# A change to a kernel

A Trainium2 kernel in Tile. Each change is traced through the code before it is run; then its result is given, and at the end why.

## The inputs

From the reference program:

~~~python
D_MODEL = 1024
BATCH = 1
SEQ = 512
DEPTH = 2
N_MIXERS = 2
BLOCK_Q = 128
EPS = 1e-6
FOX_HEADS = 16
FOX_HEAD_DIM = D_MODEL // FOX_HEADS
FOX_IN = 3 * D_MODEL + FOX_HEADS
FORGET_BIAS_INIT = 3.0
MLA_HEADS = 16
MLA_Q_RANK = 384
MLA_KV_RANK = 256
MLA_NOPE_DIM = 64
MLA_ROPE_DIM = 32
MLA_V_DIM = 64
MLA_QK_DIM = MLA_NOPE_DIM + MLA_ROPE_DIM
MLA_IN = MLA_Q_RANK + MLA_KV_RANK + MLA_ROPE_DIM
ROPE_THETA = 10000.0
N_GROUPS = 4
EXPERTS_PER_GROUP = 4
N_EXPERTS = N_GROUPS * EXPERTS_PER_GROUP
TOP_K_IN_GROUP = 2
D_EXPERT = 256
N_FOX_LAYERS = (DEPTH + 1) // 2
N_MLA_LAYERS = DEPTH // 2
DEPTH_2 = 1
CHUNK = 64
MIX_WIDTH = D_MODEL
CONV_WIDTH = MIX_WIDTH // 2
CONV_KSIZE = 31
RW_WIDTH = MIX_WIDTH - CONV_WIDTH
RW_HEAD_DIM = 64
RW_HEADS = RW_WIDTH // RW_HEAD_DIM
LORA_W = 64
LORA_A = 64
LORA_G = 128
RW_PROJ = 3 * RW_WIDTH + LORA_W + LORA_A + LORA_G
IN_PROJ = 2 * CONV_WIDTH + RW_PROJ
PEER_HEADS = 8
PEER_NKEYS = 128
PEER_TOPK = 16
PEER_QDIM = 256
LN_EPS = 1e-5
def setup_inputs(seed=0):
    out = dict(first_inputs(seed))
    for name, value in second_inputs(seed + 1).items():
        if name != "x":
            out[name + "_2"] = value
    return out
def setup_inputs(seed=0):
    import zlib
    import numpy as np
    out = dict(_drawn_inputs(seed))
    spreads = {}
    factors = {'b_ada': 3.082,
     'mix_norm': 7.409,
     'ffn_norm': 3.352,
     'fox_q_norm': 7.809,
     'fox_k_norm': 8.0,
     'mla_q_lat_norm': 8.0,
     'mla_kv_lat_norm': 8.0,
     'mla_q_norm': 8.0,
     'mla_k_norm': 8.0,
     'moe_b_grp': 8.0,
     'moe_b_rt': 8.0,
     'cond_b_2': 5.15,
     'conv_b_2': 8.0,
     'conv_ln_g_2': 55.103,
     'conv_ln_b_2': 200.0,
     'rw_w2_2': 38.852,
     'rw_a0_2': 8.0,
     'rw_kk_2': 61.047,
     'rw_ka_2': 35.507,
     'rw_rk_2': 4.498,
     'rw_lnx_g_2': 64.0,
     'rw_lnx_b_2': 200.0,
     'ln1_b_2': 2.804,
     'ln2_b_2': 2.781}
    for name, (base, spread) in spreads.items():
        noise = np.random.default_rng([zlib.crc32(name.encode()), seed]).standard_normal(out[name].shape)
        drawn = base * np.exp(spread * noise) if base else spread * noise
        out[name] = __import__('jax').numpy.asarray(drawn.astype(out[name].dtype))
    for name, factor in factors.items():
        out[name] = (out[name] * factor).astype(out[name].dtype)
    return out
~~~

## The kernel

This version passes the check below. Parts that the changes do not touch are left out, as marked.

~~~python
import contextlib
import functools
import concourse.bass as bass
import concourse.tile as tile
from concourse import mybir
from concourse.masks import make_identity
F32 = mybir.dt.float32
F32R = mybir.dt.float32r
BF16 = mybir.dt.bfloat16
I32 = mybir.dt.int32
U32 = mybir.dt.uint32
AF = mybir.ActivationFunctionType
OP = mybir.AluOpType
AX = mybir.AxisListType
PSUM = bass.MemoryType.PSUM
NEG = -1.0e30
CAP = 104
T = 512
D = 1024
class Net:
# ... lines 21 to 27 stand in the diff
        self.wp = ec(tc.tile_pool(name="wstream", bufs=1))
        self.xp = ec(tc.tile_pool(name="resid", bufs=1))
        self.sm = ec(tc.tile_pool(name="small", bufs=2))
        self.dram = ec(tc.tile_pool(name="dram", bufs=1, space=bass.MemoryType.DRAM))
        self.ps_acc = ec(tc.tile_pool(name="ps_acc", bufs=1, space=PSUM))
        self.ps = None
        self.consts()
    def psum(self, tag, bufs, shape=(128, 512), name=None):
        pool = self.ps_acc if tag == "acc" else self.ps
        return pool.tile(list(shape), F32, tag=tag, bufs=bufs, name=name or tag)
    def psum_pool(self, name):
        return self.tc.tile_pool(name=name, bufs=1, space=PSUM, reuse_waits="tile")
    def consts(self):
        nc, cp = self.nc, self.cp
        self.ident = cp.tile([128, 128], F32, name="ident")
        make_identity(nc, self.ident)
        self.ident_b = cp.tile([128, 128], BF16, name="ident_b")
        nc.vector.tensor_copy(self.ident_b, self.ident)
# ... lines 46 to 53 left out
        self.before = cp.tile([128, 128], BF16, name="before")
        nc.gpsimd.affine_select(self.before, self.ones_b, pattern=[[1, 128]], base=0, channel_multiplier=-1,
                                compare_op=OP.is_gt, fill=0.0)
# ... lines 57 to 62 left out
        self.tok = cp.tile([128, 2, 4, 2], F32, name="tok")
        for k in range(2):
            for j, base in enumerate((0, k * T - (1 << 20))):
                nc.gpsimd.iota(self.tok[:, k, :, j], pattern=[[128, 4]], base=base, channel_multiplier=1,
# ... lines 67 to 71 left out
    def wtile(self, tag, dt):
        k = self.turn[tag] = self.turn.get(tag, 0) + 1
        n = self.extra.get(tag, 0) if self.more else 0
        if n and k % (n + 4) >= 4:
            return self.more.tile([128, 1024], dt, tag=tag + "x", bufs=n, name=tag)
        return self.wp.tile([128, 1024], dt, tag=tag, bufs=4, name=tag)
    def raw(self, src):
        w = src.shape[-1]
        r = self.wtile("wraw", F32)
        self.nc.sync.dma_start(out=r[:, :w], in_=src)
        return r
    def weight(self, src, w=1024, eng=None):
        nc = self.nc
        eng = eng or nc.vector
        r = self.raw(src)
# ... lines 87 to 89 left out
        with self.tc.issue_after(hold) if hold else contextlib.nullcontext():
            nc.scalar.activation(hi[:, :w], r[:, :w], AF.Copy)
        self.low = eng.tensor_tensor(lo[:, :w], r[:, :w], hi[:, :w].bitcast(F32), op=OP.subtract).ins
        return hi, lo
    def mm3(self, out, l, r, start, stop):
        mm = self.nc.tensor.matmul
        mm(out=out, lhsT=l[0], rhs=r[0], start=start, stop=False)
        mm(out=out, lhsT=l[0], rhs=r[1], start=False, stop=False)
        mm(out=out, lhsT=l[1], rhs=r[0], start=False, stop=stop)
    def small(self, shape, name, dt=F32, bufs=2):
        return self.sm.tile(list(shape), dt, tag=name, bufs=bufs, name=name)
    def rsqrt(self, x, n, name, bufs=2):
        nc = self.nc
        p = x.shape[0]
# ... lines 104 to 106 left out
        V = nc.vector
        V.tensor_scalar(t, x.bitcast(I32), 1, None, op0=OP.arith_shift_right)
        V.tensor_scalar(y.bitcast(I32), t, -1, 0x5F3759DF, op0=OP.mult, op1=OP.add)
        for _ in range(3):
# ... lines 111 to 128 left out
        ps = self.psum("misc", 1)
# ... lines 130 to 138 left out
        row = self.wp.tile([128, 1024], F32, tag="wraw", bufs=4, name="ada_row")[:, :512]
        nc.scalar.activation(row, ps, AF.Copy)
        pt = self.psum("tr", 2)
# ... lines 142 to 148 left out
    def step(self, n):
        for _ in range(n):
            next(self.aside)
# ... lines 152 to 156 left out
    def col_sum(self, x, n, pool, square, acc=None):
        nc = self.nc
        V = nc.vector
# ... lines 160 to 162 left out
        st = self.psum("misc", 1)
# ... lines 164 to 166 left out
    def chunk_sum(self, x, n, pool, square):
        nc = self.nc
        V = nc.vector
        w = x.shape[-1]
        acc = pool.tile([128, w], F32, tag="n_acc", bufs=2, name="n_acc")
# ... lines 172 to 177 left out
        else:
            for c in range(n):
# ... lines 180 to 185 left out
                last = acc if c else t
# ... lines 187 to 196 left out
    def rms(self, x, pool, acc=None):
        k = x.shape[-1] // 128
        st = self.col_sum(x, 8, pool, True, acc)
# ... lines 200 to 202 left out
    def modulate(self, x, r, a, sh, h, pool):
        nc = self.nc
        n = x.shape[-1]
        rb = self.psum("acc", 2)
# ... lines 207 to 216 left out
        self.nc.vector.scalar_tensor_tensor(a, sc, 1.0, gain, op0=OP.add, op1=OP.mult)
        return a
    def rms_mod(self, x, gain, sc, sh, hp, pool, tiles=((0, 512),)):
# ... lines 220 to 226 left out
    def head(self, prep, o, pt, pool):
        nc = self.nc
        score, vh, vl = prep()
        yield
        pth, ptl = pt
        ps = {}
# ... lines 233 to 244 left out
        def turn(i):
# ... lines 246 to 273 left out
    def heads(self, quart, oT, pool):
        nc = self.nc
        ready, run, pt = [], [], []
        for k in range(1):
            pt.append([pool.tile([128, 13, 128], F32R, name=f"pt{k}{n}") for n in "hl"])
# ... lines 279 to 285 left out
        more = fill()
        while not ready:
            next(more)
        for head in range(16):
            r0 = (head % 2) * 64
            run.append(self.head(ready.pop(0), oT[r0:r0 + 64, head // 2, :], pt[head % len(pt)], pool))
            last = head == 15
# ... lines 293 to 301 left out
    def fox_cum(self, h, keep, pool):
        nc, A = self.nc, self.A
# ... lines 304 to 314 left out
        xf = pool.tile([16, 512], F32, name="f_x")
# ... lines 316 to 319 left out
        nc.scalar.activation(ex, ab, AF.Exp, scale=-1.0)
# ... lines 321 to 323 left out
        nc.vector.scalar_tensor_tensor(lf, xf, 0.0, ln, op0=OP.min, op1=OP.subtract)
        pt = self.psum("tr", 2)
# ... lines 326 to 341 left out
        for r in range(3):
# ... lines 343 to 349 left out
            if r < 2:
                nxt = pool.tile([16, 512], F32, tag="f_r", bufs=2, name="f_r")
# ... lines 352 to 354 left out
    def fox_heads(self, h, cum, oT, pool):
        nc, A = self.nc, self.A
# ... lines 357 to 361 left out
        def quart(quart, ready):
# ... lines 363 to 383 left out
            vh = pool.tile([128, 4, 256], F32R, tag="v_h", bufs=2, name="v_h")
# ... lines 385 to 393 left out
        def prep(quart, hh, qk, vh, vl):
            st = []
# ... lines 396 to 429 left out
        per = 1024 // n
# ... lines 431 to 458 left out
        nc, A = self.nc, self.A
        V = nc.vector
# ... lines 461 to 491 left out
        eng.tensor_tensor(t[0], x1, c, op=OP.mult)
        eng.tensor_tensor(t[1], x2, s, op=OP.mult)
        eng.tensor_tensor(t[2], x1, s, op=OP.mult)
        eng.tensor_tensor(t[3], x2, c, op=OP.mult)
        eng.tensor_tensor(x1, t[0], t[1], op=OP.subtract)
        eng.tensor_tensor(x2, t[2], t[3], op=OP.add)
    def mla(self, h, cs, pool, pre):
        nc, A = self.nc, self.A
        V = nc.vector
# ... lines 501 to 545 left out
        nc, A = self.nc, self.A
        V = nc.vector
# ... lines 548 to 614 left out
        V = self.nc.vector
        m = pool.tile([128, n], F32, name=name + "_m")
        V.tensor_reduce(m, x, axis=AX.X, op=OP.max)
# ... lines 618 to 621 left out
        V.tensor_reduce(f, e, axis=AX.X, op=OP.max)
# ... lines 623 to 625 left out
        nc, A = self.nc, self.A
# ... lines 627 to 633 left out
        V = nc.vector
        wr, br = loads
        keep = self.keep = stack.enter_context(self.pool("e_l", "right"))
# ... lines 637 to 639 left out
        acc = keep.tile([128, 512], F32, name="e_acc")
        pl = self.psum("S", 2)
        pt = self.psum("S", 2)
# ... lines 643 to 664 left out
    def moe_route(self, r, keep, pool):
        nc, A = self.nc, self.A
        V = nc.vector
        _, _, pt, br = self.begun
# ... lines 669 to 674 left out
        ge = pool.tile([128, 4, 4], F32, name="ge")
# ... lines 676 to 678 left out
        V.tensor_reduce(gs, ge, axis=AX.X, op=OP.add)
# ... lines 680 to 685 left out
        V.scalar_tensor_tensor(ig, o1, NEG, ig, op0=OP.mult, op1=OP.add)
        m2, o2 = self.first_max(ig, 4, 4, pool, "e2")
        dm = pool.tile([128, 4], F32, name="dm")
        V.tensor_tensor(dm, m2, m1, op=OP.subtract)
        nc.scalar.activation(dm, dm, AF.Exp)
        den = pool.tile([128, 4], F32, name="den")
        V.scalar_tensor_tensor(den, dm, 1.0, gs, op0=OP.add, op1=OP.mult)
# ... lines 693 to 720 left out
        V.tensor_reduce(pos, mf, axis=AX.X, op=OP.add)
# ... lines 722 to 728 left out
        V = nc.vector
        io = pool.tile([128, CAP], F32, tag="l_io", name=f"io{b}")
        nc.gpsimd.iota(io, pattern=[[1, CAP]], base=CAP * b, channel_multiplier=0, allow_small_or_imprecise_dtypes=True)
        at = pool.tile([128, 8, CAP], F32, tag="l_at", name=f"at{b}")
        V.tensor_tensor(at, io[:, None, :].to_broadcast([128, 8, CAP]), pos[:, :, None].to_broadcast([128, 8, CAP]),
                        op=OP.is_equal)
        ps = self.psum("pv", 1)
# ... lines 736 to 745 left out
    def moe_rows(self, hf, pool, dram, name):
        nc = self.nc
        rows = dram.tile([T, D], F32, name=name)
# ... lines 749 to 760 left out
    def moe_block(self, l, e, lists, rows, y, pool, first=False):
        nc, A = self.nc, self.A
        tok, row, wt = lists[0][:, 0, e:e + 1], lists[0][:, 1, e:e + 1], lists[1][:, e:e + 1]
        V = nc.vector
# ... lines 765 to 779 left out
        pa = self.psum("acc", 2)[:CAP]
# ... lines 781 to 788 left out
        sg = pool.tile([CAP, 256], F32, tag="sg", bufs=2, name="sg")
        nc.scalar.activation(sg, pa[:, :256], AF.Silu)
        hd = pool.tile([CAP, 256], F32, tag="hd", bufs=2, name="hd")
        V.scalar_tensor_tensor(hd, sg, wt, pa[:, 256:], op0=OP.mult, op1=OP.mult)
        yield
        pt = self.psum("tr", 2)
# ... lines 795 to 801 left out
        py = [self.psum("S", 2)[:CAP] for _ in range(2)]
# ... lines 803 to 829 left out
    def moe_layer(self, l, x, gain, mod):
        nc = self.nc
        V = nc.vector
        dram = self.dram
        keep = self.keep
        self.extra = dict(wraw=12, whi=3, wlo=3)
        with self.pool("e_w", "right") as self.more:
            for t in ("wraw", "whi", "wlo"):
                self.turn[t] = 3
            with self.pool("e_h") as p:
                acc, a, _, _ = self.begun
# ... lines 841 to 848 left out
                rows = self.moe_rows(h, p, dram, f"rows{l}")
# ... lines 850 to 872 left out
    def pool(self, name, side=None):
        return self.tc.tile_pool(name=name, bufs=1, reuse_waits="tile", **({"side": side} if side else {}))
# ... lines 875 to 899 left out
    def center(self, x, n, out, pool, eps, t0=0, w=T):
        nc = self.nc
        V = nc.vector
# ... lines 903 to 905 left out
        st = self.col_sum(x[:, 0:n, e], n, pool, False)
# ... lines 907 to 915 left out
        st = self.col_sum(out[:, 0:n, e], n, pool, True)
# ... lines 917 to 919 left out
        rb = self.psum("misc", 1)
        self.bcast_cols(rb, r, k)
        return rb[:, :w]
    def adaln(self, x, sc, sh, xc, h, pool, tiles=((0, 512),)):
        nc = self.nc
        a = self.small([128, 8], "n_a")
        nc.vector.tensor_scalar(a, sc, 1.0, None, op0=OP.add)
        hi, lo = h
        for t0, w in tiles:
            e = slice(t0, t0 + w)
            rb = self.center(x, 8, xc, pool, 1e-5, t0, w)
            for c in range(8):
                nc.vector.scalar_tensor_tensor(xc[:, c, e], xc[:, c, e], a[:, c:c + 1], rb, op0=OP.mult, op1=OP.mult)
                self.spread(xc[:, c, e], sh[:, c:c + 1], hi[:, c, e], lo[:, c, e], c)
    def post_ln(self, x, g, b, pool):
        nc = self.nc
        rb = self.center(x, 8, x, pool, 1e-5)
        for c in range(8):
            nc.vector.scalar_tensor_tensor(x[:, c, :], x[:, c, :], g[:, c:c + 1], rb, op0=OP.mult, op1=OP.mult)
            nc.scalar.activation(x[:, c, :], x[:, c, :], AF.Identity, bias=b[:, c:c + 1])
    def proj_feat(self, src, h, n=T, eng=None):
        w = self.weight(src, eng=eng)
        ps = self.psum("acc", 2)
        for kd in range(8):
            e = slice(kd * 128, (kd + 1) * 128)
            self.mm3(ps[:, :n], (w[0][:, e], w[1][:, e]), (h[0][:, kd, :n], h[1][:, kd, :n]), kd == 0, kd == 7)
        return ps[:, :n]
    def load_cols(self, pool, name):
        a = self.A[name]
        t = pool.tile(list(a.shape), F32, name=name)
        self.nc.scalar.dma_start(out=t, in_=a)
        return t
    def shift_mix(self, ps, mu, om, out):
        nc = self.nc
        nc.scalar.activation(out, ps, AF.Copy, scale=om)
        nc.vector.scalar_tensor_tensor(out[:, 1:], ps[:, :511], mu, out[:, 1:], op0=OP.mult, op1=OP.add)
    def head_rows(self, v, pool):
        nc = self.nc
        pt = self.psum("tr", 2)
        for i in range(4):
            nc.tensor.transpose(pt[:2, i * 128:(i + 1) * 128], v[:, 2 * i:2 * i + 2], self.ident)
        r = pool.tile([2, 512], F32, tag="hrow", bufs=2, name="hrow")
        nc.scalar.activation(r, pt[:2, :], AF.Copy)
        ps = self.psum("misc", 1)
        nc.tensor.matmul(out=ps, lhsT=self.sel2, rhs=r, start=True, stop=True)
        return ps
    def head_sums(self, sq, st):
        for i in range(4):
            self.nc.tensor.matmul(out=st[:, 2 * i:2 * i + 2], lhsT=sq[:, i * 128:(i + 1) * 128], rhs=self.half,
                                  start=True, stop=True)
    def second_consts(self, pool):
# ... lines 971 to 986 left out
        nc.vector.scalar_tensor_tensor(self.cent, self.block1, -1.0 / 64, self.ident, op0=OP.mult, op1=OP.add)
        self.incl = pool.tile([128, 128], F32, name="incl")
        nc.vector.memset(self.incl, 0.0)
        for j in range(4):
            nc.vector.memset(self.incl[32 * j:32 * j + 32, 32 * j:32 * j + 32], 1.0)
        nc.vector.tensor_tensor(self.incl, self.incl, self.tri, op=OP.mult)
        self.mask3 = pool.tile([128, 384], F32, name="mask3")
        self.strict = self.mask3[:, 128:256]
# ... lines 995 to 1026 stand in the diff
        om = pool.tile([128, 14], F32, name="one_mu")
        V.tensor_scalar(om, mu, -1.0, 1.0, op0=OP.mult, op1=OP.add)
        w0 = pool.tile([128, 512], F32, name="rw_w0")
        nc.scalar.dma_start(out=w0, in_=A["rw_w0"].to_broadcast([128, 512]))
        wa = pool.tile([128, 512], F32, name="rw_wa")
        nc.scalar.dma_start(out=wa, in_=A["rw_wa2"])
        a0 = self.load_cols(pool, "rw_a0")
        pkk = self.load_cols(pool, "rw_kk")
        pka = self.load_cols(pool, "rw_ka")
        prk = self.load_cols(pool, "rw_rk")
# ... lines 1037 to 1039 left out
        self.shift_mix(self.proj_feat(A["w_in2"][20], h), mu[:, 12:13], om[:, 12:13], lora)
        nc.scalar.activation(lora[:64, :], lora[:64, :], AF.Tanh)
        sgd = fin.tile([128, 512], F32, name="sgd")
        self.shift_mix(self.proj_feat(A["w_in2"][21], h), mu[:, 13:14], om[:, 13:14], sgd)
        nc.scalar.activation(sgd, sgd, AF.Sigmoid)
        wc = keep.tile([128, 4, 16], F32, name="wc_end")
        ar = keep.tile([128, 4, 4, 2, 128], F32, name="ar")
        be = keep.tile([128, 4, 512], F32, name="be")
        ka = keep.tile([128, 4, 512], F32, name="ka")
        vt = keep.tile([128, 4, 512], F32, name="v_tok")
        bv = fin.tile([128, 4, 512], F32, name="bv")
        cdec = 0.6065306597126334
        by32 = lambda x: x.rearrange("p (g a b) -> p g a b", g=4, b=32)
# ... lines 1053 to 1059 stand in the diff
                nc.tensor.matmul(out=ps[:, i * 128:(i + 1) * 128], lhsT=lora[:64, i * 128:(i + 1) * 128], rhs=wa[:64, ce],
                                 start=True, stop=True)
            V.tensor_tensor(sg.rearrange("p (a b) -> p a b", a=4), ps.rearrange("p (a b) -> p a b", a=4),
                            w0[:, None, ce].to_broadcast([128, 4, 128]), op=OP.add)
            nc.scalar.activation(sg, sg, AF.Sigmoid)
            at = tmp("a")
            ps = self.psum("acc", 2)
            nc.tensor.matmul(out=ps, lhsT=wa[64:, ce], rhs=lora[64:, :], start=True, stop=True)
            nc.scalar.activation(at, ps, AF.Sigmoid, bias=a0[:, c:c + 1])
            iw = tmp("iw")
            ps = self.psum("acc", 2)
            for i in range(4):
                nc.tensor.matmul(out=ps[:, i * 128:(i + 1) * 128], lhsT=sg[:, i * 128:(i + 1) * 128], rhs=self.incl,
# ... lines 1073 to 1075 left out
            nc.scalar.activation(ew[:, :, 1:33], ps.rearrange("p (a b) -> p a b", b=32), AF.Exp, scale=-cdec)
            nc.scalar.activation(iw, ps, AF.Exp, scale=cdec)
            V.tensor_copy(wc[:, c, :], ew[:, :, 32])
            k = tmp("k")
            kk = tmp("kk")
            self.shift_mix(self.proj_feat(A["w_in2"][12 + c], h), mu[:, 4 + c:5 + c], om[:, 4 + c:5 + c], k)
            V.tensor_scalar(kk, k, pkk[:, c:c + 1], None, op0=OP.mult)
            sq = tmp("r")
            nc.scalar.activation(sq, kk, AF.Square)
            st = self.psum("pv", 1)
            self.head_sums(sq, st)
            v8 = self.small([128, 8], "kk_v")
            V.tensor_scalar(v8, st[:, :8], 1e-24, None, op0=OP.max)
            row = self.head_rows(self.rsqrt(v8, 8, "kk_r"), pool)
            V.tensor_tensor(kk, kk, row, op=OP.mult)
            V.tensor_tensor(ar[:, c, :, 0, :].rearrange("p g (a b) -> p g a b", b=32), by32(kk),
                            ew[:, :, 0:32].rearrange("p (g a) b -> p g a b", g=4), op=OP.mult)
            V.tensor_tensor(be[:, c, :], kk, at, op=OP.mult)
            V.tensor_tensor(be[:, c, :], be[:, c, :], iw, op=OP.mult)
            V.tensor_scalar(at, at, pka[:, c:c + 1], oka[:, c:c + 1], op0=OP.mult, op1=OP.add)
            V.tensor_tensor(k, k, at, op=OP.mult)
            V.tensor_tensor(ka[:, c, :], k, iw, op=OP.mult)
            r = tmp("r")
            self.shift_mix(self.proj_feat(A["w_in2"][8 + c], h), mu[:, c:c + 1], om[:, c:c + 1], r)
            V.tensor_tensor(ar[:, c, :, 1, :].rearrange("p g (a b) -> p g a b", b=32), by32(r),
                            ew[:, :, 1:33].rearrange("p (g a) b -> p g a b", g=4), op=OP.mult)
            v = tmp("v")
            self.shift_mix(self.proj_feat(A["w_in2"][16 + c], h), mu[:, 8 + c:9 + c], om[:, 8 + c:9 + c], v)
            V.scalar_tensor_tensor(r, r, prk[:, c:c + 1], k, op0=OP.mult, op1=OP.mult)
            pb = self.psum("misc", 1)
            nc.tensor.matmul(out=pb, lhsT=self.block1, rhs=r, start=True, stop=True)
            V.tensor_tensor(bv[:, c, :], pb, v, op=OP.mult)
            self.to_tok(v, vt, c)
        return dict(wc=wc, ar=ar, be=be, ka=ka, sgd=sgd), vt, bv
    def to_tok(self, src, dst, c):
        nc = self.nc
        pt = self.psum("tr", 2)
# ... lines 1113 to 1122 stand in the diff
            for g in range(4):
                nc.tensor.matmul(out=ps[:, g * 128:(g + 1) * 128], lhsT=s["be"][r0:r0 + 64, c, g * 128:(g + 1) * 128],
# ... lines 1125 to 1132 stand in the diff
            e = slice(32 * cl, 32 * cl + 32)
            nc.sync.dma_start(out=ad[cl].rearrange("q s t -> s q t"),
                              in_=am[e, :, :, 32 * cl:32 * cl + 32].rearrange("s h g t -> s (h g) t"))
        nc.sync.dma_start(out=a.rearrange("q s t -> q (s t)"), in_=ad.rearrange("c q s t -> (c q) (s t)"))
# ... lines 1137 to 1241 stand in the diff
        lg = self.load_cols(pool, "rw_lnx_g")
        lb = self.load_cols(pool, "rw_lnx_b")
        g2 = self.load_cols(pool, "rw_g2")
        for c in range(4):
            ps = self.psum("acc", 2)
            nc.tensor.matmul(out=ps, lhsT=self.cent, rhs=yr[:, c, :], start=True, stop=True)
            nc.scalar.activation(yr[:, c, :], ps, AF.Copy)
            sq = pool.tile([128, 512], F32, tag="ro_sq", bufs=2, name="ro_sq")
            nc.scalar.activation(sq, ps, AF.Square)
            st = self.psum("pv", 1)
            self.head_sums(sq, st)
            v = self.small([128, 8], "ro_v")
            V.tensor_scalar(v, st[:, :8], 1.0 / 64, 64e-5, op0=OP.mult, op1=OP.add)
            row = self.head_rows(self.rsqrt(v, 8, "ro_r"), pool)
            V.scalar_tensor_tensor(yr[:, c, :], yr[:, c, :], lg[:, c:c + 1], row, op0=OP.mult, op1=OP.mult)
            V.scalar_tensor_tensor(yr[:, c, :], yr[:, c, :], lb[:, c:c + 1], bv[:, c, :], op0=OP.add, op1=OP.add)
            pg = self.psum("acc", 2)
            nc.tensor.matmul(out=pg, lhsT=g2[:, c * 128:(c + 1) * 128], rhs=s_sgd, start=True, stop=True)
            V.tensor_tensor(yr[:, c, :], pg, yr[:, c, :], op=OP.mult)
    def second_mix(self, x, mod):
        nc = self.nc
        V = nc.vector
        with self.pool("s_y") as py:
            y = py.tile([128, 8, 512], F32, name="s_y")
# ... lines 1266 to 1296 stand in the diff
            b = self.load_cols(p, "ln1_b")
            self.post_ln(x, g, b, p)
    def top16(self, x, w, v, i, pool):
        V = self.nc.vector
        V.max(out=v[:, 0:8], in_=x)
        V.max_index(out=i[:, 0:8], in_max=v[:, 0:8], in_values=x)
        y = pool.tile([128, w], F32, tag=f"t16_{w}", bufs=2, name="t16")
        V.match_replace(out=y, in_to_replace=v[:, 0:8], in_values=x, imm_value=-3.0e38)
        V.max(out=v[:, 8:16], in_=y)
        V.max_index(out=i[:, 8:16], in_max=v[:, 8:16], in_values=y)
    CAND = ((0, 1, 16, 0), (1, 1, 8, 16), (2, 1, 5, 24), (3, 1, 4, 29), (4, 1, 3, 33), (5, 3, 2, 36), (8, 8, 1, 42))
    def peer_top(self, h, v1, i1, cv, ci, pool):
        nc, A = self.nc, self.A
        V = nc.vector
        for m in range(16):
            hd, half = m // 2, m % 2
            ps = self.proj_feat(A["peer_wq"][m], h, eng=nc.gpsimd)
            q = pool.tile([128, 512], F32, tag="pq", bufs=2, name="pq")
            nc.scalar.activation(q, ps, AF.Copy)
            kt = pool.tile([128, 128], F32, tag="pk", bufs=2, name="pk")
            nc.sync.dma_start(out=kt, in_=A["peer_k"][m])
            pt = self.psum("S", 2)
            for i in range(4):
                e = slice(i * 128, (i + 1) * 128)
                nc.tensor.matmul(out=pt[:, e], lhsT=q[:, e], rhs=kt, start=True, stop=True)
            sc = pool.tile([128, 512], F32, tag="psc", bufs=2, name="psc")
            nc.scalar.activation(sc, pt, AF.Copy)
            for i in range(4):
                self.top16(sc[:, i * 128:(i + 1) * 128], 128, v1[:, i, hd, half, :], i1[:, i, hd, half, :], pool)
            if half:
                cand = pool.tile([128, 4, 50], F32, tag="cand", bufs=2, name="cand")
                for r0, n, w, at in self.CAND:
                    nc.gpsimd.tensor_tensor(cand[:, :, at:at + n * w].rearrange("p i (a b) -> p i a b", b=w),
                                            v1[:, :, hd, 0, r0:r0 + n, None].to_broadcast([128, 4, n, w]),
                                            v1[:, :, hd, 1, None, 0:w].to_broadcast([128, 4, n, w]), op=OP.add)
                for i in range(4):
                    self.top16(cand[:, i, :], 50, cv[:, i, hd, :], ci[:, i, hd, :], pool)
    def peer_pick(self, h, keep, pool):
        nc = self.nc
        V = nc.vector
        v1 = pool.tile([128, 4, 8, 2, 16], F32, name="v1")
        i1 = pool.tile([128, 4, 8, 2, 16], U32, name="i1")
        sc = pool.tile([128, 4, 8, 16], F32, name="psel")
        ci = pool.tile([128, 4, 8, 16], U32, name="pci")
        self.peer_top(h, v1, i1, sc, ci, pool)
        g = sc.rearrange("p a b k -> p (a b) k")
# ... lines 1343 to 1346 left out
        V.tensor_reduce(mx, g, axis=AX.X, op=OP.add)
# ... lines 1348 to 1352 left out
        step = pool.tile([128, 16], F32, name="step")
        nc.gpsimd.memset(step, 0.0)
        for r0, n, w, at in self.CAND:
            for r in range(r0, r0 + n):
                nc.gpsimd.memset(first[:, r:r + 1], float(at + (r - r0) * w))
                if r < 15:
                    nc.gpsimd.memset(step[:, r + 1:r + 2], float(w))
        gate = sc.rearrange("p a b k -> p a (b k)")
# ... lines 1361 to 1363 left out
        for i in (3, 0, 1, 2):
            new = lambda name, shape, dt=F32, bufs=2: pool.tile([128] + shape, dt, tag=name, bufs=bufs, name=name)
# ... lines 1366 to 1370 left out
            V.scalar_tensor_tensor(jump, jump, 64.0, step[:, None, :].to_broadcast([128, 8, 16]), op0=OP.mult, op1=OP.add)
# ... lines 1372 to 1374 left out
            ge = new("pge", [8, 16, 16], BF16)
# ... lines 1376 to 1407 left out
    def peer_gates(self, trip, gd, pool):
        nc = self.nc
        V = nc.vector
        io = pool.tile([128, 128], F32, name="io")
        nc.gpsimd.iota(io, pattern=[[1, 128]], base=0, channel_multiplier=0, allow_small_or_imprecise_dtypes=True)
        tr = trip.rearrange("p a b c -> p a (b c)")
        for blk in range(12):
            st = pool.tile([128, 128, 32], F32, tag="stage", bufs=2, name="stage")
            for oc in range(4):
                t0 = blk * 32 + oc * 8
                a1 = pool.tile([128, 8, 128], F32, tag="a1", bufs=2, name="a1")
                for t in range(8):
# ... lines 1420 to 1424 left out
                    else:
                        eng = V if t < 3 else nc.gpsimd
# ... lines 1427 to 1439 left out
    def peer_layer(self, x, mod):
        nc, A = self.nc, self.A
        V = nc.vector
        NZ, ND = 20, 16
# ... lines 1444 to 1446 left out
        with self.pool("p_keep") as keep:
# ... lines 1448 to 1452 left out
            xf = x.rearrange("p a b -> p (a b)")
# ... lines 1454 to 1473 left out
            with self.pool("p_run") as p, self.psum_pool("ps_y") as py:
# ... lines 1475 to 1484 left out
                        z8[b] = p.tile([128, 8], F32, tag="pz", bufs=3, name="pz")
# ... lines 1486 to 1495 left out
                def fetch(a):
# ... lines 1497 to 1506 left out
                    turn = nc.gpsimd.tensor_tensor(hid.rearrange("p (b t) -> p b t", t=32),
# ... lines 1508 to 1526 left out
                nxt = fetch(0)
                for a in range(128):
                    hh, hl, w, low = nxt
                    if a < 127:
                        nxt = fetch(a + 1)
# ... lines 1532 to 1547 left out
        V = nc.vector
# ... lines 1549 to 1571 left out
    def peer_out(self, y, y3, grow, xr, pool):
        nc, A = self.nc, self.A
        V = nc.vector
# ... lines 1575 to 1578 left out
        for tiles in ((3,), (0, 1, 2)):
# ... lines 1580 to 1582 left out
            rows = []
# ... lines 1584 to 1606 left out
        nc, A = self.nc, self.A
# ... lines 1608 to 1726 left out
~~~

## The check

Each version is built for the chip and then run in the instruction-level simulator with its race detector on. The run must end, and the outputs must be finite and agree with the reference within bounds. A version can fail by a data race, a semaphore race, a deadlock, NaN or inf, wrong values, a read of memory that it has not written, or a refusal by the build. The simulator fills memory that was never written with NaN and refuses most reads of bytes that still belong to an earlier tile. Tile gives a tile its slot at its first write; tiles of one tag take their slots in the order in which the code first writes them, while other ready work may be reordered; a deadlock over slots is found when the kernel is built. The race detector takes semaphore waits and drains, with what follows from them, as order. Queue order serves between TensorE's matmuls and transposes, except in the row-tile case below; on another engine it does not order a compute instruction's write after an earlier compute instruction's read, whatever the distance. It also counts as data races, when nothing orders them, two engines on one PSUM bank and 32-partition quadrant, reads included; two matmuls from different row tiles of one tiling mode into one bank and quadrant; and two Pool instructions in which different Q7 cores both read or both write the same 16 partitions, the cores being counted from each operand's start partition. A wait on an engine's compute instruction covers its earlier compute instructions. Most reads of SBUF or PSUM bytes last written under another tensor's name are refused, padding included.

## Change 1, to the kernel above

~~~diff
--- before.py
+++ after.py
@@ -21,7 +21,7 @@
     def __init__(self, nc, tc, ctx, A, out, dbg=None):
         self.nc, self.tc, self.ctx, self.A, self.out = nc, tc, ctx, A, out
         self.dbg = dbg or {}
-        self.more, self.extra, self.turn = None, {}, {}
+        self.more, self.extra, self.turn, self.ND = None, {}, {}, 10
         self.holds, self.hold = [], None
         ec = ctx.enter_context
         self.cp = ec(tc.tile_pool(name="const", bufs=1))
@@ -995,32 +995,50 @@
         nc.vector.tensor_tensor(self.strict, self.incl, self.ident, op=OP.subtract)
         nc.vector.tensor_copy(self.mask3[:, 0:128], self.incl)
         nc.vector.tensor_copy(self.mask3[:, 256:384], self.incl)
-    def conv(self, h, y, pool):
-        nc = self.nc
-        V = nc.vector
-        cw = self.load_cols(pool, "conv_w")
-        cb = self.load_cols(pool, "conv_b")
+    def conv_in(self, h, room, sg):
+        nc = self.nc
+        self.u = []
+        for c in range(4):
+            u = room[:, c * 542:(c + 1) * 542]
+            nc.gpsimd.memset(u[:, :30], 0.0)
+            pb = self.proj_feat(self.A["w_in2"][4 + c], h, eng=nc.gpsimd)
+            nc.scalar.activation(sg, pb, AF.Sigmoid)
+            pa = self.proj_feat(self.A["w_in2"][c], h, eng=nc.gpsimd)
+            nc.vector.tensor_tensor(u[:, 30:], pa, sg, op=OP.mult)
+            self.u.append(u)
+            yield
+    def conv_taps(self, acc, room, after):
+        nc = self.nc
+        V = nc.vector
+        cw, cb = self.conv_w
+        ND = self.ND
+        for c in range(4):
+            u = self.u[c]
+            tap = lambda j: (u[:, j:j + 512], cw[:, c, j:j + 1])
+            sums = room[:, 2168:2680]
+            with self.tc.issue_after(after):
+                V.tensor_scalar(acc[:, c, :], tap(0)[0], tap(0)[1], cb[:, c:c + 1], op0=OP.mult, op1=OP.add)
+            nc.scalar.activation(sums, tap(30)[0], AF.Copy, scale=tap(30)[1])
+            for j in range(ND, 30):
+                t = room[:, 2680 + j % 2 * 512:3192 + j % 2 * 512]
+                nc.scalar.activation(t, tap(j)[0], AF.Copy, scale=tap(j)[1])
+                nc.gpsimd.tensor_tensor(sums, sums, t, op=OP.add)
+                k = j - ND + 1
+                if k < ND:
+                    V.scalar_tensor_tensor(acc[:, c, :], *tap(k), acc[:, c, :], op0=OP.mult, op1=OP.add)
+                yield
+            V.tensor_tensor(acc[:, c, :], acc[:, c, :], sums, op=OP.add)
+            yield
+    def conv_end(self, y, pool):
+        nc = self.nc
         g = self.load_cols(pool, "conv_ln_g")
         b = self.load_cols(pool, "conv_ln_b")
         acc = y[:, 0:4]
-        for c in range(4):
-            self.step(4)
-            u = pool.tile([128, 542], F32, tag="cv_u", bufs=2, name="cv_u")
-            nc.gpsimd.memset(u[:, :30], 0.0)
-            pb = self.proj_feat(self.A["w_in2"][4 + c], h)
-            sg = pool.tile([128, 512], F32, tag="cv_sg", bufs=2, name="cv_sg")
-            nc.scalar.activation(sg, pb, AF.Sigmoid)
-            pa = self.proj_feat(self.A["w_in2"][c], h)
-            V.tensor_tensor(u[:, 30:], pa, sg, op=OP.mult)
-            V.tensor_scalar(acc[:, c, :], u[:, 0:512], cw[:, c, 0:1], cb[:, c:c + 1], op0=OP.mult, op1=OP.add)
-            for j in range(1, 31):
-                V.scalar_tensor_tensor(acc[:, c, :], u[:, j:j + 512], cw[:, c, j:j + 1], acc[:, c, :], op0=OP.mult,
-                                       op1=OP.add)
         rb = self.center(acc, 4, acc, pool, 1e-5)
         for c in range(4):
-            V.scalar_tensor_tensor(acc[:, c, :], acc[:, c, :], g[:, c:c + 1], rb, op0=OP.mult, op1=OP.mult)
+            nc.vector.scalar_tensor_tensor(acc[:, c, :], acc[:, c, :], g[:, c:c + 1], rb, op0=OP.mult, op1=OP.mult)
             nc.scalar.activation(y[:, c, :], acc[:, c, :], AF.Silu, bias=b[:, c:c + 1])
-    def rwkv_in(self, h, keep, fin, pool):
+    def rwkv_in(self, h, keep, fin, room, pool):
         nc, A = self.nc, self.A
         V = nc.vector
         mu = self.load_cols(pool, "mu_shift")
@@ -1053,7 +1071,7 @@
         for c in range(4):
             self.step(4)
             ce = slice(c * 128, (c + 1) * 128)
-            tmp = lambda name, bufs=1: pool.tile([128, 512], F32, tag="i_" + name, bufs=bufs, name=name)
+            tmp = lambda name: room[:, ("sg", "a", "iw", "k", "kk", "r", "v").index(name), :]
             sg = tmp("sg")
             ps = self.psum("acc", 2)
             for i in range(4):
@@ -1113,10 +1131,9 @@
         for i in range(4):
             nc.tensor.transpose(pt[:, i * 128:(i + 1) * 128], src[:, i * 128:(i + 1) * 128], self.ident)
         nc.scalar.activation(dst[:, :, c * 128:(c + 1) * 128], pt.rearrange("p (a b) -> p a b", a=4), AF.Copy)
-    def rwkv_solve(self, s, xbd, pool):
-        nc = self.nc
-        V = nc.vector
-        am = pool.tile([128, 8, 4, 128], F32, name="am")
+    def rwkv_solve(self, s, am, room):
+        nc = self.nc
+        V = nc.vector
         for hd in range(8):
             r0, c = (hd % 2) * 64, hd // 2
             ps = self.psum("S", 2)
@@ -1125,8 +1142,7 @@
                                  rhs=s["ar"][r0:r0 + 64, c, g, 0, :], start=True, stop=True)
             V.tensor_tensor(am[:, hd], ps.rearrange("p (a b) -> p a b", a=4),
                             self.strict[:, None, :].to_broadcast([128, 4, 128]), op=OP.mult)
-        a = pool.tile([128, 32, 32], F32, name="sys_a")
-        x = pool.tile([128, 32, 32], F32, name="sys_x")
+        a, x, tmp = [room[:, k:k + 2, :].rearrange("p a (b c) -> p (a b) c", c=32) for k in (0, 2, 4)]
         ad = self.dram.tile([4, 32, 32, 32], F32, name="sys_ad")
         xd = self.dram.tile([4, 32, 32, 32], F32, name="sys_xd")
         for cl in range(4):
@@ -1137,105 +1153,116 @@
         V.memset(x, 0.0)
         for t in range(32):
             V.memset(x[:, t, t:t + 1], 1.0)
-        tmp = pool.tile([128, 32, 32], F32, name="sys_t")
         for t in range(1, 32):
             V.tensor_tensor(tmp[:, :t, :t], x[:, :t, :t], a[:, :t, t].rearrange("p (o u) -> p o u", o=1).to_broadcast([128, t, t]),
                             op=OP.mult)
-            V.tensor_reduce(x[:, :t, t], tmp[:, :t, :t], axis=AX.X, op=OP.add, negate=True)
+            last = V.tensor_reduce(x[:, :t, t], tmp[:, :t, :t], axis=AX.X, op=OP.add, negate=True).ins
         nc.sync.dma_start(out=xd.rearrange("c q s t -> (c q) (s t)"), in_=x.rearrange("q s t -> q (s t)"))
         for cl in range(4):
             e = slice(32 * cl, 32 * cl + 32)
-            nc.sync.dma_start(out=xbd[e, :, :, 32 * cl:32 * cl + 32].rearrange("s h g t -> s (h g) t"),
+            nc.sync.dma_start(out=am[e, :, :, 32 * cl:32 * cl + 32].rearrange("s h g t -> s (h g) t"),
                               in_=xd[cl].rearrange("q s t -> s q t"))
-    def rwkv_scan(self, s, xbd, vt, y, pool):
+        return last
+    def rwkv_terms(self, s, xbd, vt, g, pool):
         nc = self.nc
         V = nc.vector
         mm = nc.tensor.matmul
         wc = s["wc"]
+        ge = slice(g * 128, (g + 1) * 128)
+        big = lambda name, shape, bufs=2: pool.tile([128] + shape, F32, tag=name, bufs=bufs, name=name)
+        tok = []
+        for name, src in (("b_tok", s["be"]), ("k_tok", s["ka"])):
+            t = big("wc", [512], 1)
+            V.tensor_tensor(t.rearrange("p (c a b) -> p c a b", c=4, b=32), src[:, :, ge].rearrange("p c (a b) -> p c a b", b=32),
+                            wc[:, :, 4 * g:4 * g + 4, None].to_broadcast([128, 4, 4, 32]), op=OP.mult)
+            pt = self.psum("tr", 2)
+            for c in range(4):
+                nc.tensor.transpose(pt[:, c * 128:(c + 1) * 128], t[:, c * 128:(c + 1) * 128], self.ident)
+            d = big(name, [512])
+            nc.scalar.activation(d, pt, AF.Copy)
+            tok.append(d)
+        bt, kt = tok
+        q1, q2 = big("q1", [4, 128]), big("q2", [4, 128])
+        mt, u = [self.wp.tile([128, 1024], F32, tag="wraw", bufs=4, name=n).rearrange("p (c n k) -> p c n k", c=4, n=4)
+                 for n in ("mt", "u")]
+        yield q1, q2, mt, u
+        for c in range(4):
+            rhs = big("rhs", [2, 128])
+            pt = self.psum("tr", 2)
+            nc.tensor.transpose(pt[:, :128], s["ar"][:, c, g, 0, :], self.ident)
+            nc.scalar.activation(rhs[:, :, 0:64], pt[:, :128].rearrange("p (a b) -> p a b", a=2), AF.Copy)
+            pm = self.psum("pv", 1)
+            pq = self.psum("acc", 2)
+            for j in range(2):
+                hd = 2 * c + j
+                r0 = 64 * j
+                he = slice(hd * 64, (hd + 1) * 64)
+                vh = vt[:, g, he]
+                sc = self.psum("S", 2)
+                mm(out=sc[:, 0:128], lhsT=s["be"][r0:r0 + 64, c, ge], rhs=s["ar"][r0:r0 + 64, c, g, 1, :],
+                   start=True, stop=True)
+                mm(out=sc[:, 128:384], lhsT=s["ka"][r0:r0 + 64, c, ge],
+                   rhs=s["ar"][r0:r0 + 64, c, g, :, :].rearrange("p a b -> p (a b)"), start=True, stop=True)
+                sb = big("sb", [3, 128], 3)
+                V.tensor_tensor(sb.rearrange("p a b -> p (a b)"), sc[:, 0:384], self.mask3, op=OP.mult)
+                pz = self.psum("tr", 2)
+                mm(out=pz[:, 0:64], lhsT=sb[:, 1, :], rhs=vh, start=True, stop=True)
+                nc.scalar.activation(rhs[:, j, 64:128], pz[:, 0:64], AF.Copy)
+                mm(out=pz[:, 128:256], lhsT=xbd[:, hd, g, :], rhs=rhs[:, j, :], start=True, stop=True)
+                p = big("p12", [128], 3)
+                nc.scalar.activation(p, pz[:, 128:256], AF.Copy, scale=-1.0)
+                mm(out=pq[r0:r0 + 64, 0:128], lhsT=p[:, 0:64], rhs=sb[:, 0, :], start=True, stop=True)
+                mm(out=pq[r0:r0 + 64, 128:256], lhsT=p[:, 64:128], rhs=sb[:, 0, :], start=True, stop=False)
+                mm(out=pq[r0:r0 + 64, 128:256], lhsT=vh, rhs=sb[:, 2, :], start=False, stop=True)
+                for cl in range(4):
+                    k = slice(32 * cl, 32 * cl + 32)
+                    o = pm[r0:r0 + 64, cl * 64:(cl + 1) * 64]
+                    mm(out=o, lhsT=p[k, 0:64], rhs=bt[k, he], start=True, stop=True)
+                    o = pm[r0:r0 + 64, 256 + cl * 64:320 + cl * 64]
+                    mm(out=o, lhsT=bt[k, he], rhs=p[k, 64:128], start=True, stop=False)
+                    mm(out=o, lhsT=kt[k, he], rhs=vt[k, g, he], start=False, stop=True)
+            V.tensor_tensor(q1[:, c, :], pq[:, 0:128], s["ar"][:, c, g, 1, :], op=OP.add)
+            nc.scalar.activation(q2[:, c, :], pq[:, 128:256], AF.Copy)
+            nc.scalar.activation(u[:, c], pm[:, 256:512].rearrange("p (a b) -> p a b", a=4), AF.Copy)
+            for cl in range(4):
+                V.scalar_tensor_tensor(mt[:, c, cl, :], self.id2, wc[:, c, 4 * g + cl:4 * g + cl + 1],
+                                       pm[:, cl * 64:(cl + 1) * 64], op0=OP.mult, op1=OP.add)
+            yield
+    def rwkv_scan(self, s, xbd, vt, y, pool):
+        nc = self.nc
+        V = nc.vector
+        mm = nc.tensor.matmul
         st = pool.tile([128, 4, 64], F32, tag="state", bufs=3, name="state")
         V.memset(st, 0.0)
+        rows = lambda hd: (slice((hd % 2) * 64, (hd % 2) * 64 + 64), hd // 2)
+        gen = self.rwkv_terms(s, xbd, vt, 0, pool)
+        nxt = next(gen)
+        for _ in gen:
+            yield
         for g in range(4):
-            ge = slice(g * 128, (g + 1) * 128)
-            big = lambda name, n=512, bufs=2: pool.tile([128, n], F32, tag=name, bufs=bufs, name=name)
-            tok = []
-            for name, src in (("b_tok", s["be"]), ("k_tok", s["ka"])):
-                t = big("wc", bufs=1)
-                V.tensor_tensor(t.rearrange("p (c a b) -> p c a b", c=4, b=32),
-                                src[:, :, ge].rearrange("p c (a b) -> p c a b", b=32),
-                                wc[:, :, 4 * g:4 * g + 4, None].to_broadcast([128, 4, 4, 32]), op=OP.mult)
-                pt = self.psum("tr", 2)
-                for c in range(4):
-                    nc.tensor.transpose(pt[:, c * 128:(c + 1) * 128], t[:, c * 128:(c + 1) * 128], self.ident)
-                d = pool.tile([128, 4, 512], F32, tag=name, bufs=1, name=name)
-                for cl in range(4):
-                    m = self.incl[:, 32 * cl + 31:32 * cl + 32]
-                    if cl % 2:
-                        nc.scalar.activation(d[:, cl, :], pt, AF.Copy, scale=m)
-                    else:
-                        V.tensor_scalar(d[:, cl, :], pt, m, None, op0=OP.mult)
-                tok.append(d)
-            bt, kt = tok
-            q1 = big("q1").rearrange("p (c t) -> p c t", c=4)
-            q2 = big("q2").rearrange("p (c t) -> p c t", c=4)
-            mt = big("mt", 1024).rearrange("p (c n k) -> p c n k", c=4, n=4)
-            p2 = big("p2", bufs=1).rearrange("p (h v) -> p h v", h=8)
-            for c in range(4):
-                rhs = pool.tile([128, 2, 128], F32, tag="rhs", bufs=2, name="rhs")
-                pt = self.psum("tr", 2)
-                nc.tensor.transpose(pt[:, :128], s["ar"][:, c, g, 0, :], self.ident)
-                nc.scalar.activation(rhs[:, :, 0:64], pt[:, :128].rearrange("p (a b) -> p a b", a=2), AF.Copy)
-                pm = self.psum("pv", 1)
-                pq = self.psum("acc", 2)
-                for j in range(2):
-                    hd = 2 * c + j
-                    r0 = 64 * j
-                    vh = vt[:, g, hd * 64:(hd + 1) * 64]
-                    sc = self.psum("S", 2)
-                    mm(out=sc[:, 0:128], lhsT=s["be"][r0:r0 + 64, c, ge], rhs=s["ar"][r0:r0 + 64, c, g, 1, :],
-                       start=True, stop=True)
-                    mm(out=sc[:, 128:384], lhsT=s["ka"][r0:r0 + 64, c, ge],
-                       rhs=s["ar"][r0:r0 + 64, c, g, :, :].rearrange("p a b -> p (a b)"), start=True, stop=True)
-                    sb = pool.tile([128, 3, 128], F32, tag="sb", bufs=2, name="sb")
-                    V.tensor_tensor(sb.rearrange("p a b -> p (a b)"), sc[:, 0:384], self.mask3, op=OP.mult)
-                    pz = self.psum("tr", 2)
-                    mm(out=pz[:, 0:64], lhsT=sb[:, 1, :], rhs=vh, start=True, stop=True)
-                    nc.scalar.activation(rhs[:, j, 64:128], pz[:, 0:64], AF.Copy)
-                    mm(out=pz[:, 128:256], lhsT=xbd[:, hd, g, :], rhs=rhs[:, j, :], start=True, stop=True)
-                    p = pool.tile([128, 128], F32, tag="p12", bufs=2, name="p12")
-                    nc.scalar.activation(p, pz[:, 128:256], AF.Copy, scale=-1.0)
-                    nc.gpsimd.tensor_copy(p2[:, hd, :], p[:, 64:128])
-                    mm(out=pq[r0:r0 + 64, 0:128], lhsT=p[:, 0:64], rhs=sb[:, 0, :], start=True, stop=True)
-                    mm(out=pq[r0:r0 + 64, 128:256], lhsT=p[:, 64:128], rhs=sb[:, 0, :], start=True, stop=False)
-                    mm(out=pq[r0:r0 + 64, 128:256], lhsT=vh, rhs=sb[:, 2, :], start=False, stop=True)
-                    mm(out=pm[r0:r0 + 64, 0:256], lhsT=p[:, 0:64], rhs=bt[:, :, hd * 64:(hd + 1) * 64], start=True,
-                       stop=True)
-                V.tensor_tensor(q1[:, c, :], pq[:, 0:128], s["ar"][:, c, g, 1, :], op=OP.add)
-                nc.scalar.activation(q2[:, c, :], pq[:, 128:256], AF.Copy)
-                for cl in range(4):
-                    V.scalar_tensor_tensor(mt[:, c, cl, :], self.id2, wc[:, c, 4 * g + cl:4 * g + cl + 1],
-                                           pm[:, cl * 64:(cl + 1) * 64], op0=OP.mult, op1=OP.add)
+            q1, q2, mt, u = nxt
+            if g < 3:
+                gen = self.rwkv_terms(s, xbd, vt, g + 1, pool)
+                nxt = next(gen)
             for cl in range(4):
                 n = 4 * g + cl
                 e = slice(32 * cl, 32 * cl + 32)
-                py = self.psum("acc", 2)
+                ps = self.psum("misc", 1)
+                if n < 15:
+                    for hd in range(8):
+                        r, c = rows(hd)
+                        mm(out=ps[r, 128 + c * 64:192 + c * 64], lhsT=mt[r, c, cl, :], rhs=st[r, c, :], start=True, stop=True)
                 for hd in range(8):
-                    r0, c = (hd % 2) * 64, hd // 2
-                    mm(out=py[r0:r0 + 64, c * 32:(c + 1) * 32], lhsT=st[r0:r0 + 64, c, :], rhs=q1[r0:r0 + 64, c, e],
-                       start=True, stop=True)
-                V.tensor_tensor(y[:, :, 32 * n:32 * n + 32], py[:, :128].rearrange("p (a b) -> p a b", a=4), q2[:, :, e],
+                    r, c = rows(hd)
+                    mm(out=ps[r, c * 32:(c + 1) * 32], lhsT=st[r, c, :], rhs=q1[r, c, e], start=True, stop=True)
+                if n < 15:
+                    st = pool.tile([128, 4, 64], F32, tag="state", bufs=3, name="state")
+                    V.tensor_tensor(st, ps[:, 128:384].rearrange("p (a b) -> p a b", a=4), u[:, :, cl, :], op=OP.add)
+                V.tensor_tensor(y[:, :, 32 * n:32 * n + 32], ps[:, :128].rearrange("p (a b) -> p a b", a=4), q2[:, :, e],
                                 op=OP.add)
-                if n == 15:
-                    break
-                ps = self.psum("S", 2)
-                for hd in range(8):
-                    r0, c = (hd % 2) * 64, hd // 2
-                    o = ps[r0:r0 + 64, c * 64:(c + 1) * 64]
-                    he = slice(hd * 64, (hd + 1) * 64)
-                    mm(out=o, lhsT=bt[:, cl, he], rhs=p2[:, hd, :], start=True, stop=False)
-                    mm(out=o, lhsT=kt[:, cl, he], rhs=vt[:, g, he], start=False, stop=False)
-                    mm(out=o, lhsT=mt[r0:r0 + 64, c, cl, :], rhs=st[r0:r0 + 64, c, :], start=False, stop=True)
-                st = pool.tile([128, 4, 64], F32, tag="state", bufs=3, name="state")
-                V.tensor_copy(st, ps[:, :256].rearrange("p (a b) -> p a b", a=4))
+                if g < 3:
+                    next(gen, None)
+                yield
     def rwkv_out(self, yr, s_sgd, bv, pool):
         nc = self.nc
         V = nc.vector
@@ -1266,31 +1293,39 @@
             self.id2 = py.tile([128, 64], F32, name="id2")
             V.tensor_tensor(self.id2, self.ident[:, 0:64], self.ident[:, 64:128], op=OP.add)
             self.second_consts(py)
+            yr = y[:, 4:8]
+            xf = x.rearrange("p a b -> p (a b)")
+            xd = self.dram.tile([128, 8, 512], F32, name="s_xd")
+            nc.sync.dma_start(out=xd, in_=x)
             with self.pool("s_fin") as fin:
-                with self.pool("s_keep") as keep:
+                self.conv_w = self.load_cols(fin, "conv_w"), self.load_cols(fin, "conv_b")
+                with self.pool("s_keep") as keep, self.pool("s_mix", "right") as px:
                     with self.pool("s_h") as ph:
                         with self.pool("s_pre") as pre:
                             h = [ph.tile([128, 8, 512], F32R, name=n) for n in ("h_hi", "h_lo")]
                             self.adaln(x, mod[:, 8:16], mod[:, 0:8], y, h, pre, tiles=[(128 * i, 128) for i in range(4)])
-                        with self.pool("s_conv") as p:
-                            self.conv(h, y, p)
                         with self.pool("s_in") as p:
-                            s, vt, bv = self.rwkv_in(h, keep, fin, p)
-                    with self.pool("s_mix") as px:
+                            s, vt, bv = self.rwkv_in(h, keep, fin, y, p)
                         xbd = px.tile([128, 8, 4, 128], F32, name="xbd")
-                        nc.gpsimd.memset(xbd, 0.0)
-                        with self.pool("s_solve") as p:
-                            self.rwkv_solve(s, xbd, p)
-                        yr = y[:, 4:8]
-                        with self.pool("s_scan") as p:
-                            self.rwkv_scan(s, xbd, vt, yr, p)
+                        solved = self.rwkv_solve(s, xbd, y)
+                        for _ in self.conv_in(h, xf, y[:, 6, :]):
+                            self.step(4)
+                    taps = self.conv_taps(y, xf, solved)
+                    with self.pool("s_scan") as p:
+                        for _ in self.rwkv_scan(s, xbd, vt, yr, p):
+                            for _ in range(4):
+                                next(taps, None)
+                        for _ in taps:
+                            pass
+                nc.sync.dma_start(out=x, in_=xd)
                 with self.pool("s_out") as p:
+                    self.conv_end(y, p)
                     self.rwkv_out(yr, s["sgd"], bv, p)
             if "yd" in self.dbg:
                 nc.sync.dma_start(out=self.dbg["yd"], in_=y)
             with self.pool("s_proj") as p:
                 for c in range(8):
-                    V.tensor_scalar(x[:, c, :], x[:, c, :], 2.0 ** 0.25, None, op0=OP.mult)
+                    nc.scalar.activation(x[:, c, :], x[:, c, :], AF.Copy, scale=2.0 ** 0.25)
                 self.out_proj(x, y, self.A["w_out2"], mod[:, 16:24], p)
         with self.pool("s_ln") as p:
             g = self.load_cols(p, "ln1_g")
~~~

### Trace

1. Hunks in order.
- `__init__`: adds `self.ND = 10`.
- `conv` is split into `conv_in` (u in `xf`, sg in `y[:, 6, :]`), `conv_taps` (taps spread over VectorE, ScalarE and GpSimd, scratch in `xf`) and `conv_end`; `rwkv_in` gains `room`.
- `tmp`: scratch becomes `y[:, 0..6, :]`.
- `rwkv_solve`: `am` is `xbd`; `a, x, tmp` are `y[:, 0:2]`, `y[:, 2:4]`, `y[:, 4:6]`; the solution is DMA'd into the diagonal blocks of `am`.
- New generator `rwkv_terms`: unmasked `bt`, `kt` [128, 512]; `mt`, `u` on tag `wraw` (bufs 4); `pm` (tag `pv`) filled by 32-row matmuls.
- `rwkv_scan`: one `misc` bank holds state and output; terms of g+1 are interleaved.
- `second_mix`: `x` saved to `xd` and restored; `s_mix` on the right side; the `xbd` memset is removed; the x scaling moves to ScalarE.

2. Scratch in `y` for `rwkv_in`. Rows are sg 0, a 1, iw 2, k 3, kk 4, r 5, v 6. `adaln` uses `y` as `xc` and finishes `h` first. `sq = tmp("r")` and `r = tmp("r")` share row 5; `head_sums(sq, st)` reads it before `shift_mix` writes `r`, a write-after-read in one tile that Tile tracks. Each row is written before it is read in each trip.

3. Removed `memset(xbd, 0.0)`. Are the off-diagonal blocks written? `V.tensor_tensor(am[:, hd], ps..., self.strict...)` writes all [128, 4, 128] for hd 0..7. `strict = incl - ident`, and `incl` is zero outside the 32×32 diagonal blocks, so those entries become 0 for finite scores. The DMA from `xd` then overwrites the diagonal blocks, after `ad` has read them through the chain ad → a → x → xd. `xbd` holds the same values as before.

4. Layout of `xf`, 4096 columns. u for c = 0..3 takes 0:542, 542:1084, 1084:1626, 1626:2168. `sums` is 2168:2680; `t` is 2680:3192 or 3192:3704. No overlap, and 3704 < 4096. `xd` reads `x` before the memset of `u[:, :30]` writes it; the restore is traced after the last tap. `y[:, 6, :]` is outside the solve's rows 0:6, and the scan writes rows 4:8 later in trace order.

5. Tap count. VectorE: tap 0 with bias, then k = j − 9 for j = 10..18 gives k = 1..9. ScalarE: tap 30 into `sums`, taps 10..29 into `t`, which GpSimd adds. All 31 taps appear once. The GpSimd add uses partitions 0..127 on every operand, so each Q7 core keeps its own 16 partitions. `self.step(4)` still runs eight times.

6. Slots. `wraw` with 4 slots: mt, u of g and of g+1 are live together, exactly 4. For g+2 the tiles are first written after g's last reads, which are traced in iteration g; they wait on release only. No `weight` load is traced during the scan. `q1`, `q2` have bufs 2 for two live groups; `b_tok`, `k_tok` have bufs 2 as well. `state` has bufs 3. `tr`: `pt` is released by the `rhs` copy, then `pz` for j = 0 and 1. No cycle is visible.

7. Generator count. `rwkv_terms` yields once with the tiles, then after each c. In the loop `next(gen)` takes the tiles and four `next(gen, None)` run c = 0..3. All of `q1`, `q2`, `mt`, `u` for g+1 are written before iteration g+1 reads them.

8. `pm` matmuls, the new access. `pm = self.psum("pv", 1)` is [128, 512] fp32, 2 KiB per partition, one bank. For j = 0, r0 = 0, all outputs sit on partitions 0:64, quadrants 0 and 1:
- cl 0: `lhsT=p[0:32, 0:64]`, `rhs=bt[0:32, he]` → columns 0:64; then `bt[0:32]`/`p[0:32]` and `kt[0:32]`/`vt[0:32]` → columns 256:320. Row tile at 0.
- cl 1: operands start at partition 32 → columns 64:128 and 320:384. Row tile at 32.
- cl 2: partition 64 → 128:192, 384:448. cl 3: partition 96 → 192:256, 448:512.
All twelve have K = 32, M = 64, one tiling mode, and differ only in row tile. The Trainium skill, TensorE: Matmul & The Clock Gate, states that the row position follows the operands' start partition, with 0/32/64/96 legal, and that matmuls in distinct row groups run concurrently. So the operands are legal by that page.

9. Is the cl 1 matmul ordered after the cl 0 ones? Its inputs `p`, `bt` are already waited on by cl 0's first matmul; `kt` and `vt` were written earlier. Its output columns 64:128 are disjoint from 0:64 and 256:320. Both are TensorE instructions, so only queue order stands, and the check excludes queue order across row tiles. The Trainium skill, PSUM — Partial Sum Buffer, says different row tiles may not access one bank at once, that software must synchronise them, and that this collides on a shared bank × quadrant. Here cl 0 and cl 1 write one bank, quadrants 0 and 1, back to back, with no wait. The removed code avoided this with a masked `bt` and one K = 128 matmul into `pm[r0:r0 + 64, 0:256]`. This is a data race, first reached at g = 0, c = 0, j = 0, cl = 1.

10. Written-bits in `pm`. Each group's `start=True` clears the bits of the bank's quadrants; the pair into 256 + 64·cl is issued consecutively, so in issue order the `start=False` matmul adds onto its own first. Finished groups keep their data, since only bits are cleared.

11. Scan bank `misc`. hd even: operands at partition 0, output on 0:64; hd odd: operands at 64, output on 64:128. Different row tiles land in different quadrants, so no collision. Both readers of `ps` are VectorE. In `pm` the readers are ScalarE (`u`) and VectorE (`mt`) on one bank; Tile serialises two engines within a tensor. Values: the old state was bt·p2 + kt·v + mt·st; now `u` holds the first two per chunk and the add supplies them.

12. Space. `s_mix` (`xbd`, 16 KiB per partition) now coexists with `s_h` (32 KiB), while `am`, the solve scratch and the `i_` tags of `tmp` leave the pools. The lines that size the other pools are left out, so the total cannot be formed.

13. Weighing. No printed line gives a build refusal or a slot cycle, and no earlier race shows in steps 2 to 7. The row-tile writes of step 9 occur on every schedule, at the first head of the first group. The forecast is a data race on the `pv` bank.

Verdict before the run: it fails with a data race (chance of passing: 7 in 100).

### Result

The version failed with a data race.

~~~text
PsumBankConflict: PSUM bank conflict (core 0): PE WRITE(pv_28652) and the earlier PE WRITE(pv_28652) both use PSUM bank 7, partitions 0-31, and nothing orders them: the earlier instruction is PE instruction #6551 and engine PE is only synchronized with PE instructions through #6544. PSUM collision: two Tensor Engine matmuls from different row tiles (stationary operands at SBUF partitions 0 and 32, tiling mode 32x64) write the same PSUM bank quadrant (partitions 0-63 and 0-63) without ordering. The PE array runs different row tiles of one tiling mode concurrently; on trn2 this is NRT error 1004 (PSUM_COLLISION) at 4 or more fp32 columns per matmul and silently wrong sums at 1-2 columns.
Prior Instruction I-28670 :  PE Matmult out=[dt.float32@pv_28652_set+256:[[512, 64], [1, 64]]] in=[dt.float32@v_tok_27379_set:[[2048, 32], [1, 64]], dt.float32@k_tok_28642_set:[[512, 32], [1, 64]]] start_tensor_calc=False stop_tensor_calc=True tile_size=(32, 64) tile_position=(0, 0) 
Current Instruction I-28671 :  PE Matmult out=[dt.float32@pv_28652_set+64:[[512, 64], [1, 64]]] in=[dt.float32@b_tok_28633_set+16384:[[512, 32], [1, 64]], dt.float32@p12_28663_set+4096:[[128, 32], [1, 64]]] start_tensor_calc=True stop_tensor_calc=True tile_size=(32, 64) tile_position=(32, 0) 
~~~

## Trying a fix

Steps 8 and 9 found this fault. Prior I-28670 is the `kt`/`vt` matmul at `pm` offset 256, position (0, 0); current I-28671 is the `p`/`bt` matmul at offset 64, position (32, 0). The repair must supply one row tile: masked tokens, K = 128.

~~~diff
--- before.py
+++ after.py
@@ -1179,6 +1179,11 @@
             for c in range(4):
                 nc.tensor.transpose(pt[:, c * 128:(c + 1) * 128], t[:, c * 128:(c + 1) * 128], self.ident)
-            d = big(name, [512])
-            nc.scalar.activation(d, pt, AF.Copy)
+            d = big(name, [4, 512], 1)
+            for cl in range(4):
+                m = self.incl[:, 32 * cl + 31:32 * cl + 32]
+                if cl % 2:
+                    nc.scalar.activation(d[:, cl, :], pt, AF.Copy, scale=m)
+                else:
+                    V.tensor_scalar(d[:, cl, :], pt, m, None, op0=OP.mult)
             tok.append(d)
         bt, kt = tok
@@ -1215,11 +1220,9 @@
                 mm(out=pq[r0:r0 + 64, 128:256], lhsT=p[:, 64:128], rhs=sb[:, 0, :], start=True, stop=False)
                 mm(out=pq[r0:r0 + 64, 128:256], lhsT=vh, rhs=sb[:, 2, :], start=False, stop=True)
+                mm(out=pm[r0:r0 + 64, 0:256], lhsT=p[:, 0:64], rhs=bt[:, :, he], start=True, stop=True)
                 for cl in range(4):
-                    k = slice(32 * cl, 32 * cl + 32)
-                    o = pm[r0:r0 + 64, cl * 64:(cl + 1) * 64]
-                    mm(out=o, lhsT=p[k, 0:64], rhs=bt[k, he], start=True, stop=True)
                     o = pm[r0:r0 + 64, 256 + cl * 64:320 + cl * 64]
-                    mm(out=o, lhsT=bt[k, he], rhs=p[k, 64:128], start=True, stop=False)
-                    mm(out=o, lhsT=kt[k, he], rhs=vt[k, g, he], start=False, stop=True)
+                    mm(out=o, lhsT=bt[:, cl, he], rhs=p[:, 64:128], start=True, stop=False)
+                    mm(out=o, lhsT=kt[:, cl, he], rhs=vh, start=False, stop=True)
             V.tensor_tensor(q1[:, c, :], pq[:, 0:128], s["ar"][:, c, g, 1, :], op=OP.add)
             nc.scalar.activation(q2[:, c, :], pq[:, 128:256], AF.Copy)
~~~

Every matmul into `pm` now takes all 128 rows, so no two row tiles meet in the bank, and the zeroed rows keep each chunk's sum. The masked tiles take 16 KiB per partition where the plain ones took 8; the scan pool comes to about 37 KiB against 45 before the change. One buffer suffices, since group g's reads are traced before g + 1 writes. A later fault that this race hid remains the main risk. Chance of passing: 82 in 100.

The patched version passed the check.

The pass confirms that one row tile for all `pm` writes removes the collision, and that the masked tiles fit and build; the patched version was not run on a chip. The patch cures the fault. One row tile is not the only repair, as the try has it: a separate PSUM bank for each row tile, or a wait between writes from different row tiles, would also meet the rule. The patch gives up the 32-row slices, and with one buffer group g + 1's masked tiles wait for group g's reads. No other printed place needs mending: the `misc` bank's row tiles 0 and 64 write different quadrants.

## Why change 1 failed

The rule stands in the message and in the Trainium skill, PSUM — Partial Sum Buffer: different row tiles of one tiling mode must not write one bank and quadrant unsynchronised, even at disjoint columns. Both give error 1004 from 4 fp32 columns; these matmuls have 64, so a chip is harmed too (not run). Before the change, the scale `m` zeroed the rows outside chunk `cl`, so operands kept all 128 partitions and queue order sufficed.

The trace in hindsight. Steps 8 and 9 decided it: they foresaw the pair of matmuls that the message names.

Step 12 could not form the space total, which rests on left-out pool sizes; both versions were built and ran, so space sufficed, and the slot count of step 6 met no cycle at build. Step 10's issue order among the `pm` matmuls is kept in the patched version, whose values agreed with the reference. The patched version differs only inside `rwkv_terms`, so the changes that steps 2 to 5, 7 and 11 looked at passed with it in the simulator, though no run tested one of them alone.

To carry over. When a change replaces a masked 128-partition matmul by matmuls on 32-partition slices of the operands, list each matmul's operand start partition against its PSUM bank and output quadrants. Writes from different row tiles of one tiling mode into one bank and quadrant can collide even at disjoint columns unless a wait or an explicit drain orders them; queue order does not separate them.
